# A change to a kernel

A Trainium2 kernel in raw Bass. Each change is traced through the code before it is run; then its result is given, and at the end why.

## The inputs

From the reference program:

~~~python
D_MODEL = 2048
BATCH = 1
SEQ = 256
DEPTH = 1
CHUNK = 64
HEAD_DIM = 64
N_HEADS_SWA = 16
N_KV_SWA = 4
N_HEADS_FOX = 16
WINDOW = 128
WINDOW_CHUNKS = WINDOW // CHUNK
Q_BLOCK = 128
ROPE_THETA = 10000.0
D_FF = 5632
CONV_W = 3
EPS = 1e-5
NEG_INF = -1e30
MIX_WIDTH = (N_HEADS_SWA + N_HEADS_FOX) * HEAD_DIM
SWA_Q = N_HEADS_SWA * HEAD_DIM
SWA_KV = N_KV_SWA * HEAD_DIM
FOX_W = N_HEADS_FOX * HEAD_DIM
IN_SPLITS = (SWA_Q, SWA_KV, SWA_KV, FOX_W, FOX_W, FOX_W, N_HEADS_FOX)
IN_WIDTH = SWA_Q + 2 * SWA_KV + 3 * FOX_W + N_HEADS_FOX
kernel_name = "hymba_swa_sink_fox_convffn"
_drawn_inputs = setup_inputs
def setup_inputs(seed: int = 0) -> dict:
    key = jax.random.key(seed)
    ks = jax.random.split(key, 14)
    f32 = jnp.float32
    x = jax.random.normal(ks[0], (BATCH, SEQ, D_MODEL), f32)
    norm_mix = 1.0 + 0.02 * jax.random.normal(ks[1], (DEPTH, D_MODEL), f32)
    w_in = jax.random.normal(ks[2], (DEPTH, D_MODEL, IN_WIDTH), f32) * D_MODEL ** -0.5
    sinks = 0.5 * jax.random.normal(ks[3], (DEPTH, N_HEADS_SWA), f32)
    b_f = jax.random.uniform(ks[4], (DEPTH, N_HEADS_FOX), f32, 1.0, 5.0)
    w_o = jax.random.normal(ks[5], (DEPTH, MIX_WIDTH, D_MODEL), f32) * MIX_WIDTH ** -0.5
    norm_ffn = 1.0 + 0.02 * jax.random.normal(ks[6], (DEPTH, D_MODEL), f32)
    w_up = jax.random.normal(ks[7], (DEPTH, D_MODEL, 2 * D_FF), f32) * D_MODEL ** -0.5
    conv_w = jax.random.normal(ks[8], (DEPTH, CONV_W, 2 * D_FF), f32) * CONV_W ** -0.5
    conv_b = 0.01 * jax.random.normal(ks[9], (DEPTH, 2 * D_FF), f32)
    w_down = jax.random.normal(ks[10], (DEPTH, D_FF, D_MODEL), f32) * D_FF ** -0.5
    norm_final = 1.0 + 0.02 * jax.random.normal(ks[11], (D_MODEL,), f32)
    return {"x": x, "norm_mix": norm_mix, "w_in": w_in, "sinks": sinks, "b_f": b_f,
            "w_o": w_o, "norm_ffn": norm_ffn, "w_up": w_up, "conv_w": conv_w,
            "conv_b": conv_b, "w_down": w_down, "norm_final": norm_final}
def setup_inputs(seed=0):
    import zlib
    import numpy as np
    out = dict(_drawn_inputs(seed))
    spreads = {}
    factors = {'norm_mix': 5.78, 'sinks': 8.0, 'norm_ffn': 3.85, 'conv_b': 8.0, 'norm_final': 2.909}
    for name, (base, spread) in spreads.items():
        noise = np.random.default_rng([zlib.crc32(name.encode()), seed]).standard_normal(out[name].shape)
        drawn = base * np.exp(spread * noise) if base else spread * noise
        out[name] = __import__('jax').numpy.asarray(drawn.astype(out[name].dtype))
    for name, factor in factors.items():
        out[name] = (out[name] * factor).astype(out[name].dtype)
    return out
~~~

## The kernel

This version passes the check below. Parts that the changes do not touch are left out, as marked.

~~~python
import numpy as np
import concourse.bass as bass
from concourse import mybir
from contextlib import ExitStack
F32 = mybir.dt.float32
R32 = mybir.dt.float32r
ALU = mybir.AluOpType
ACT = mybir.ActivationFunctionType
AX = mybir.AxisListType
P = 128
D = 2048
S = 256
KB = D // P
MT = S // P
HD = 64
NKV = 4
NH = 16
F = 5632
FB = F // P
EPS = 1e-5
QSCALE = HD ** -0.5
COL_QA, COL_KA, COL_VA = 0, 1024, 1280
COL_QF, COL_KF, COL_VF, COL_F = 1536, 2560, 3584, 4608
RING = 4
WARM = 9
WARM_AGAIN = 6
LEAD = 3
TILE = 1024
VA_COLS = 256 + NH
SLOT = 4 * VA_COLS
QUADS = 4
UP_PAIRS = FB // 4
QUAD_STEPS = 8
UP_DVE_STEPS = 10
GROUPS = D // 512
DOWN_TILES = FB // 2
T_QUAD = 8
QUAD_TILES = 16
VALUE_TILES = tuple(range(12, 16))
T_WO = T_QUAD + QUADS * QUAD_TILES
PAIRS = KB // 2
# ... lines 42 to 48 stand in the diff
SUMS_AFTER = ((9, 10, 11, 13, 14, 15, 17, 18, 19, 20), (4, 5, 7, 8, 9, 10, 12, 13, 14, 15))
EXTRA = 2
COMBINE = {0: (0,), 1: (1, 2), 2: (3,), 3: (4,)}
A11, A21, A12, A22 = (0, 0), (0, 1), (1, 0), (1, 1)
S2, S4, S3, S1 = range(4)
def down_plan():
    plan = []
    for g in range(2):
        for i, (half, kt) in enumerate((half, kt) for half in range(2) for kt in PLAIN_KT):
            plan.append((g, "plain", half, kt))
            if i in SUMS_AFTER[g]:
                plan += [(g, "sums", part, SUM_KT[SUMS_AFTER[g].index(i)]) for part in range(4)]
    return plan
DOWN = down_plan()
DOWN_END = len(DOWN)
T_END = T_DOWN + DOWN_END
GROUP_END = [max(t for t, d in enumerate(DOWN) if d[0] == g) + 1 for g in range(2)]
SUMS_END = [max(t for t, d in enumerate(DOWN) if d[0] == g and d[1] == "sums") + 1 for g in range(2)]
def sums_index(t):
    return sum(1 for d in DOWN[:t] if d[1] == "sums" and d[2] == 0)
def raw_slot(t):
    return t % RING if t < 4 * RING else (t - 3 * RING) % (RING + EXTRA)
def raw_before(t):
    return [s for s in range(t) if raw_slot(s) == raw_slot(t)]
def slot_loads(t):
    slot = raw_slot(t)
    return (T_DOWN // RING * 16 + (32 if slot % 2 == 0 else 0) if slot < RING else 0) + 16 * (len(raw_before(t)) + 1)
TSUMS = 2 * len(SUM_KT)
TSUM_TURNS = TSUMS // 2
TURN_DMAS = 10
assert TSUMS % 2 == 0
def turn_tile(turn, k):
    first, last = T_WO + 8, T_DOWN - 2
    return first + (turn * TURN_DMAS + k) * (last - first) // (TSUM_TURNS * TURN_DMAS)
WO_ORDER = [(0, 0), (0, 1), (0, 2), (0, 4), (0, 5), (0, 6), (1, 0), (1, 1), (1, 2), (1, 4),
            (1, 5), (0, 3), (0, 7), (1, 6), (1, 3), (1, 7)] + [(n, p) for n in (2, 3) for p in range(PAIRS)]
WO_LAST = [max(s for s, (g, _) in enumerate(WO_ORDER) if g == n) for n in range(GROUPS)]
WO_FIRST = [min(s for s, (g, _) in enumerate(WO_ORDER) if g == n) for n in range(GROUPS)]
BLOCK = 32
SIDE = P // BLOCK
PARTS_A, PARTS_F, PARTS_Y = 16 * SIDE, 2 * 16 * SIDE, 16 * SIDE
WO_TILES = len(WO_ORDER)
MOVES = {0: (0, 5), 1: (5, 9), 2: (9, 13), 3: (13, SIDE * SIDE)}
SUMS_AHEAD = 6
def step_of(j, v, per, c):
    return j * (2 * per) + (v * per + c)
Y_TURNED = 4
Y_OUT = LEAD + RING
NEXT = QUAD_TILES
PE_SCORES = 13
SOFTMAX = 14
DVE_NORM_A = 15
ACT_EXP = {15: 0, NEXT: 1}
DVE_NORM = {NEXT: 0, NEXT + 1: 1}
TURN_A = NEXT
TURN = {NEXT + 1: 0, NEXT + 2: 1}
# ... lines 105 to 134 left out
def program(nc, x, norm_mix, w_in, sinks, b_f, w_o, norm_ffn, w_up, conv_w, conv_b, w_down, norm_final,
            ident_c, tri_c, mask_b_c, cos_c, sin_c, out):
    ctx = ExitStack()
    with ctx:
# ... lines 139 to 147 left out
        nat = sb("nat", [P, MT, D])
# ... lines 149 to 210 left out
        gfin = sb("gfin", [P, D])
# ... lines 212 to 223 left out
        z_gain = sb("z_gain", [P, MT, 512])
# ... lines 225 to 241 left out
        d_id, d_nrm, d_cnv, d_cst, d_tab, d_gf, d_out = (sem(n) for n in (
            "d_id", "d_nrm", "d_cnv", "d_cst", "d_tab", "d_gf", "d_out"))
# ... lines 244 to 269 left out
        z_s, zsq_s, z_tot, z_root, z_rms, fin_a, fin_d, part_s, last_s = (sem(n) for n in (
            "z_s", "zsq_s", "z_tot", "z_root", "z_rms", "fin_a", "fin_d", "part_s", "last_s"))
# ... lines 272 to 293 left out
        rows = flat[:, D:D + 5 * P].rearrange("p (j n) -> p j n", j=5)
# ... lines 295 to 306 left out
        ss3 = small[:, 8:16].rearrange("p (m g) -> p m g", m=2)
        part3 = small[:, 16:18]
        root3 = small[:, 18:20]
        r3 = small[:, 20:22]
# ... lines 311 to 321 left out
        def _(sp):
            def load_x(c):
                for m in range(MT):
                    sp.dma_start(nat[:, m, c * 512:(c + 1) * 512],
                                 x[0, m * P:(m + 1) * P, c * 512:(c + 1) * 512]).then_inc(d_x[c], 16)
            def load(t, slot, dst, src):
                sp.wait_ge(lo_done, t - (RING - 1))
                sp.dma_start(dst, src).then_inc(d_w[slot], 16)
            def blocks_out(part, q, landed):
                c0, n = quarters[part]
                sp.wait_ge(pt_s, q * 3 + (part + 1))
                for a in range(SIDE):
                    sp.dma_start(flat[:, c0 + a * n * BLOCK:c0 + (a + 1) * n * BLOCK],
                                 prob_t[a * BLOCK:(a + 1) * BLOCK, c0:c0 + n * P].rearrange("p (b x) -> p b x", b=SIDE)).then_inc(landed, 16)
# ... lines 336 to 345 left out
            for kt in range(4):
                va_slot, ka_slot = 2 * kt % RING, (2 * kt + 1) % RING
                if kt == 0:
                    load_x(0)
                    sp.dma_start(rows[0:KB, 0], norm_mix.rearrange("a (b p) -> (a b) p", p=P)).then_inc(d_nrm, 16)
                if 2 * kt >= RING:
                    sp.wait_ge(lo_done, 2 * kt - (RING - 1))
                sp.dma_start(with_gates(raw, va_slot)[:, :, 0:256], win[kt][:, :, COL_VA:COL_VA + 256]).then_inc(d_w[va_slot], 16)
                sp.dma_start(with_gates(raw, va_slot)[:, :, 256:VA_COLS], win[kt][:, :, COL_F:COL_F + NH]).then_inc(d_w[va_slot], 16)
                if 2 * kt >= RING:
                    sp.wait_ge(lo_done, 2 * kt + 1 - (RING - 1))
                sp.dma_start(narrow(raw, ka_slot), win[kt][:, :, COL_KA:COL_KA + 256]).then_inc(d_w[ka_slot], 16)
                if kt < 3:
                    load_x(kt + 1)
            for dst, src in ((cos_t[:], cos_c), (sin_t[:], sin_c), (tri_f[:], tri_c), (mask_b[:], mask_b_c)):
                sp.dma_start(dst, src).then_inc(d_tab, 16)
            def quad(j, attend):
                for n, col in enumerate((COL_QA, COL_KF, COL_QF, COL_VF)):
                    load_unit(j, n, j * 256 + col, attend)
                    if n == 2:
                        sp.wait_ge(nft_out, 16)
                        sp.wait_ge(fcum_s, 1)
                        sp.wait_ge(trig_s, 2)
                        sp.dma_start(key_bias[:, bass.ds(j * 4, 4), P:384],
                                     nft_dram[bass.ds(j * 4, 4)].partition_broadcast(P)).then_inc(d_bias, 16)
            quad(0, False)
            with sp.Fori(1, QUADS) as j:
                quad(j, True)
            def y_out(s):
                if s in WO_LAST:
                    n = WO_LAST.index(s)
                    sp.wait_ge(yturn_s, n + 1)
                    for a in range(SIDE):
                        c0 = n % 2 * 1024 + a * 256
                        sp.dma_start(flat[:, c0:c0 + 256],
                                     prob_t[a * BLOCK:(a + 1) * BLOCK, n % 2 * 1024:(n % 2 + 1) * 1024].rearrange(
                                         "p (b x) -> p b x", b=SIDE)).then_inc(d_y[n % 2], 16)
            def up_loads(j, first):
                for v in range(2):
                    for kt in range(UP_TILES):
                        load(step_of(j, v, UP_TILES, T_UP + kt), kt % RING, wide(raw, kt % RING),
                             wup[kt][:, :, bass.ds(j * 512 + v * F, 512)])
                        if first and v == 0:
                            y_out(WO_TILES + kt - Y_OUT)
            for s, (n, pair) in enumerate(WO_ORDER):
                load(T_WO + s, s % RING, wide(raw, s % RING), wo[pair][:, :, n * 512:(n + 1) * 512])
                attention(s + NEXT, QUADS - 1)
                y_out(s - Y_OUT)
            up_loads(0, True)
            with sp.Fori(1, UP_PAIRS) as j:
                up_loads(j, False)
            for t, (g, kind, part, kt) in enumerate(DOWN):
                if t < RING:
                    sp.wait_ge(lo_done, T_DOWN + t - (RING - 1))
                elif raw_before(t):
                    sp.wait_ge(lo_done, T_DOWN + raw_before(t)[-1] + 1)
                else:
                    sp.wait_ge(glo_s, UP_PAIRS)
                dst = down_raw(t)[:, 0:TILE]
                if kind == "plain" or part == 0:
                    sp.dma_start(dst.rearrange("p (c n) -> p c n", c=2),
                                 wdn[kt][:, :, (2 * g + part) * 512:(2 * g + part + 1) * 512]).then_inc(d_w[raw_slot(t)], 16)
                elif part == 1:
                    sp.dma_start(dst[:, 512:TILE], wdn[kt][:, 1, (2 * g + 1) * 512:(2 * g + 2) * 512]).then_inc(d_w[raw_slot(t)], 16)
                else:
                    j = sums_index(t - part)
# ... lines 412 to 427 stand in the diff
            pool.wait_ge(d_x[1], 32)
            for j in range(3):
                pool.dma_start(rows[0:2 * FB, 1 + j], conv_w[0, j].rearrange("(b p) -> b p", p=P)).then_inc(d_cnv, 16)
            pool.dma_start(rows[0:2 * FB, 4], conv_b.rearrange("a (b p) -> (a b) p", p=P)).then_inc(d_cnv, 16)
            for dst, src in ((nsink[:, 0], sinks[0].partition_broadcast(P)), (nsink[:, 1], sinks[0].partition_broadcast(P)), (bf_b[:], b_f[0].partition_broadcast(P))):
                pool.dma_start(dst, src).then_inc(d_cst, 16)
            for c in range(4):
                pool.wait_ge(d_x[c], 32)
            def weights(j):
                g = j // len(SUM_KT)
                return wdn[SUM_KT[j % len(SUM_KT)]], slice(g * TILE, (g + 1) * TILE), slice(g * TILE + 512, (g + 1) * TILE)
            def one_at_a_time(turn, step, i):
                if 5 * turn + step > 0:
                    pool.wait_ge(t_done[i], 16 * (5 * turn + step))
                pool.wait_ge(mm_done, turn_tile(turn, 2 * step + i))
            def sums_ready(turn):
                for i in range(2):
                    pool.wait_ge(t_done[i], 16 * 5 * (turn + 1))
                    if 2 * turn + i > 0:
                        pool.wait_ge(tsum_s, 2 * turn + i)
                    pool.memset(small[:, 94:95], 0.0).then_inc(tsum_s, 1)
            def weight_sums(turn):
                for i in range(2):
                    j = 2 * turn + i
                    w, both, right = weights(j)
                    one_at_a_time(turn, 0, i)
                    pool.dma_start(t13_dram[j], w[:, 0, both]).then_inc(t_done[i], 16)
                for i in range(2):
                    j = 2 * turn + i
                    w, both, right = weights(j)
                    one_at_a_time(turn, 1, i)
                    pool.dma_start(t42_dram[j], w[:, 1, both]).then_inc(t_done[i], 16)
                for i in range(2):
                    j = 2 * turn + i
                    w, both, right = weights(j)
                    one_at_a_time(turn, 2, i)
                    pool.dma_start(t13_dram[j].rearrange("p (c n) -> p c n", c=2), w[:, :, right],
                                   accum_op=ALU.add).then_inc(t_done[i], 16)
                for i in range(2):
                    j = 2 * turn + i
                    one_at_a_time(turn, 3, i)
                    pool.dma_start(t42_dram[j, :, 512:TILE], t13_dram[j, :, 0:512], accum_op=ALU.add).then_inc(t_done[i], 16)
                for i in range(2):
                    j = 2 * turn + i
                    one_at_a_time(turn, 4, i)
                    pool.dma_start(t42_dram[j, :, 0:512], t42_dram[j, :, 512:TILE], accum_op=ALU.add).then_inc(t_done[i], 16)
                sums_ready(turn)
            def copy_group_a(j):
                pool.tensor_copy(kq[:], kta[:, bass.ds(j, 1), :].rearrange("p a n -> p (a n)"))
                pool.tensor_copy(vq, va[:, :, bass.ds(j * HD, HD)])
                pool.tensor_copy(nsq[:].rearrange("p h g e -> p g e h"),
                                 nsink[:, :, bass.ds(j * 4, 4)].rearrange("p g (e h) -> p g e h", h=2)).then_inc(quad_s, 1)
            pool.wait_ge(nft_s, 1)
            pool.dma_start(nft_dram, nft[:]).then_inc(nft_out, 16)
            pool.wait_ge(fcum_s, 1)
# ... lines 483 to 495 left out
            pool.dma_start(gfin[:], norm_final.partition_broadcast(P)).then_inc(d_gf, 16)
        @block.scalar
        def _(act):
# ... lines 499 to 522 left out
            def square(m):
# ... lines 524 to 527 left out
                st.done(act.activation(flat[:, 0:D], nat[:, m, :], ACT.Square, accum_out=ss1[:, m:m + 1]))
# ... lines 529 to 565 left out
            act.activation(root1, ss1, ACT.Sqrt, bias=eps, scale=1.0 / D).then_inc(rms1_root, 1)
# ... lines 567 to 582 left out
            def attention(s, q):
                if s == SOFTMAX:
                    act.wait_ge(maxa_s, q + 1)
                    for i in range(8):
                        act.activation(prob_a[:, i], sc_a[:, i], ACT.Exp, bias=stat_a[:, 0, i:i + 1],
                                       accum_out=stat_a[:, 1, i:i + 1])
                    act.activation(stat_a[:, 3], stat_a[:, 2], ACT.Exp).then_inc(expa_s, 1)
                if s in ACT_EXP:
                    p = ACT_EXP[s]
                    act.wait_ge(negmax_s, q * 2 + (p + 1))
                    for t, (c0, c1) in enumerate(((0, 128), (128, 384))):
                        for h in range(2):
                            pr = prob_f[:, p, h, c0:c1]
                            ins = act.activation(pr, pr, ACT.Exp, bias=stat_f[:, p, 0, 2 * t + h:2 * t + h + 1],
                                                 accum_out=stat_f[:, p, 1, 2 * t + h:2 * t + h + 1])
# ... lines 598 to 654 left out
            def y_squares(n):
                if n > 0:
                    act.wait_ge(ysq_s, MT * n)
                for m in range(MT):
                    act.wait_ge(y_s, 2 * n + m + 1)
                    act.activation(ysq[:, m], nat[:, m, n * 512:(n + 1) * 512], ACT.Square,
                                   accum_out=ss2[:, m, n:n + 1]).then_inc(ysq_s, 1)
# ... lines 662 to 673 left out
            def root_of_squares(s):
                if s == 1:
                    act.wait_ge(y2_tot, 1)
                    act.activation(root2, tot2, ACT.Sqrt, bias=eps, scale=1.0 / D).then_inc(y2_root, 1)
# ... lines 678 to 733 left out
                up_step(j, 0, False)
                up_step(j, 1, False)
            def squares(n):
                if n > 0:
                    act.wait_ge(zsq_s, n)
                for m in range(MT):
                    act.wait_ge(z_s, 2 * n + (m + 5))
                    ins = act.activation(z_gain[:, m], nat[:, m, n * 512:(n + 1) * 512], ACT.Square,
                                         accum_out=ss3[:, m, n:n + 1])
                ins.then_inc(zsq_s, 1)
            def down_hi(t):
                slot = t % RING
                g, kind, part, kt = DOWN[t]
                c0 = 512 if kind == "sums" and part == 1 else 0
                act.wait_ge(d_w[raw_slot(t)], slot_loads(t))
                act.wait_ge(mm_done, T_DOWN + t - (RING - 1))
                act.activation(hi[:, slot, c0:TILE], down_raw(t)[:, c0:TILE], ACT.Copy).then_inc(hi_done, 1)
            def sums_hi(q):
                act.wait_ge(s_fp, 4 * q + 4)
                act.activation(s_hi[:, q], sums[:, 0:384], ACT.Copy)
                act.activation(g_hi[:, 2 * SUM_KT[q], P:2 * P], sums[:, 384:512], ACT.Copy).then_inc(shi_s, 1)
            last_step = (UP_PAIRS - 1, 1)
            half = SIDE * SIDE // 2
            for t in range(DOWN_END):
                if t == 6:
                    act.activation(small[:, 24:25], eps, ACT.Sqrt)
                if t + LEAD < DOWN_END:
                    down_hi(t + LEAD)
                if t < 2:
                    ins = move_blocks(*last_step, t * half // 2, (t + 1) * half // 2, T_DOWN)
                if t == 1:
                    ins.then_inc(moved_s, 1)
                if t == 1:
                    silu_gate(UP_PAIRS - 1)
                if t in (3, 4):
                    conv_first(*last_step, t - 3)
                if t == 9:
                    gated_hi(UP_PAIRS - 1)
                if 0 < t < GROUP_END[0] - SUMS_AHEAD and DOWN[t + SUMS_AHEAD][:3] == (0, "sums", 0):
                    sums_hi(sums_index(t + SUMS_AHEAD))
                for g in range(2):
                    if t == SUMS_END[g]:
                        act.wait_ge(mm_done, T_DOWN + SUMS_END[g])
                        if g == 0:
                            act.wait_ge(slo_s, len(SUM_KT))
                        act.activation(sums_of[g], p1, ACT.Copy).then_inc(first_s, 1)
                if t == SUMS_END[1]:
                    squares(0)
                if t == SUMS_END[1] + 1:
                    squares(1)
                if t == SUMS_END[1] + 3:
                    squares(2)
            act.wait_ge(part_s, 1)
            for m in range(MT):
                if m == 0:
                    act.wait_ge(z_s, 2 * 3 + 5)
                else:
                    act.wait_ge(last_s, 2)
                z = (nat[:, 0, 3 * 512:D], p8)[m]
                act.activation(gfin[:, m * 512:(m + 1) * 512], z, ACT.Square, accum_out=ss3[:, m, 3:4]).then_inc(zsq_s, 1)
                act.wait_ge(zsq_s, 4 + m)
                act.activation(root3[:, m:m + 1], ss3[:, m, 3:4], ACT.Sqrt, bias=part3[:, m:m + 1],
                               scale=1.0 / D).then_inc(z_root, 1)
                act.wait_ge(z_rms, m + 4)
                for c0, c1 in zip(OUT_CUTS[0:2], OUT_CUTS[1:3]):
                    act.activation(nat[:, m, c0:c1], nat[:, m, c0:c1], ACT.Copy, scale=r3[:, m:m + 1]).then_inc(fin_a, 1)
            act.wait_ge(fin_a, 4)
            act.dma_start(out[0, P:2 * P, OUT_CUTS[1]:OUT_CUTS[2]], nat[:, 1, OUT_CUTS[1]:OUT_CUTS[2]]).then_inc(d_out, 16)
        @block.vector
        def _(dve):
            st = Steps(dve, dve_step)
            def split_lo(t, slot, paired=False):
                dve.wait_ge(hi_done, t + 1)
                if paired:
                    both = side_by_side(slot)
                    dve.tensor_tensor(both[:, :, 1], narrow(raw, slot), both[:, :, 0].bitcast(F32),
                                      ALU.subtract).then_inc(lo_done, 1)
                    return
                n = SLOT if isinstance(t, int) and t < T_QUAD and t % 2 == 0 else TILE
                dve.tensor_tensor(lo[:, slot, 0:n], raw[:, slot, 0:n], hi[:, slot, 0:n].bitcast(F32),
                                  ALU.subtract).then_inc(lo_done, 1)
            def split_lo_part(t, c):
                if c == 3:
                    dve.wait_ge(hi_done, t + 1)
                else:
                    dve.wait_ge(hi_part, 3 * PARTED.index(t) + c + 1)
                ins = dve.tensor_tensor(with_gates(lo, t)[:, c], with_gates(raw, t)[:, c], with_gates(hi, t)[:, c].bitcast(F32),
                                        ALU.subtract)
                ins.then_inc(lo_done if c == 3 else lo_part, 1)
            def input_lo(c):
                dve.wait_ge(xhi, c + 1)
                dve.scalar_tensor_tensor(act_lo[:, c], x_banks[c][:, 0:S], g1[:, c:c + 1],
                                         act_hi[:, c].bitcast(F32), ALU.mult, ALU.subtract).then_inc(xlo, 1)
            dve.memset(small[:, 92:93], 0.0).then_inc(z_s, 4)
            dve.memset(eps, EPS).then_inc(pad_s, 1)
            dve.wait_ge(cst_c, 1)
            for c in range(4):
                input_lo(c)
                if c % 2 == 1:
                    split_lo_part(0, c - 1)
                    split_lo_part(0, c)
            split_lo(1, 1)
            for c in range(4, 8):
                input_lo(c)
            for c in range(4):
                split_lo_part(2, c)
            split_lo(3, 3)
            split_lo(4, 0)
            for c in range(8, 12):
                input_lo(c)
            split_lo(5, 1)
            dve.wait_ge(d_cst, 48)
            dve.tensor_scalar(nsink[:], nsink[:], -1.0, None, ALU.mult).then_inc(nsink_s, 1)
            split_lo(6, 2)
            for c in range(12, 16):
                input_lo(c)
            split_lo(7, 3)
            dve.wait_ge(rms1_root, 1)
            dve.reciprocal(r1c, root1).then_inc(rms1_done, 1)
            dve.wait_ge(rms1_done, 1)
            dve.wait_ge(d_id, 16)
            for m in range(MT):
                dve.tensor_scalar(diag[:, m], ident[:], r1c[:, m:m + 1], None, ALU.mult).then_inc(diag_done, 1)
# ... lines 857 to 862 left out
            def rope(dst, scale):
                st.done(dve.scalar_tensor_tensor(rope_a[:], rope_a[:], scale,
                                                 cos_r[:].unsqueeze(1).broadcast_to([P, 2, S]), ALU.mult, ALU.mult))
                st.done(dve.tensor_tensor(swap[:], swap[:], sin_r[:].unsqueeze(1).broadcast_to([P, 2, S]), ALU.mult))
# ... lines 867 to 870 left out
            for m in range(MT):
                st.done(dve.scalar_tensor_tensor(fg[:, 0, m], pj[:, m, 256:VA_COLS], r1c[:, m:m + 1],
                                                 bf_b[:], ALU.mult, ALU.add))
            st.wait()
            dve.scalar_tensor_tensor(fg[:, 1], fg[:, 0], -1.0, fg[:, 0], ALU.mult, ALU.max).then_inc(f_abs, 1)
# ... lines 876 to 887 left out
            dve.tensor_tensor(cos_r[:], cos_t[:], r1b[:], ALU.mult).then_inc(trig_s, 1)
            dve.tensor_tensor(sin_r[:], sin_t[:], r1b[:], ALU.mult).then_inc(trig_s, 1)
            dve.wait_ge(trig_s, 2)
            def turn_quarters(part):
                c0, n = quarters[part]
                rows = flat[:, c0:c0 + n * P].rearrange("p (k b i) -> p b k i", k=n, b=SIDE)
                cols = prob_t[:, c0:c0 + n * P].rearrange("p (b k i) -> p b k i", k=n, b=SIDE)
                dve.transpose(cols, rows).then_inc(pt_s, 1)
            def attention(s, q):
# ... lines 897 to 905 left out
                for p in range(2) if s == SOFTMAX else ():
# ... lines 907 to 910 left out
                    for t, (c0, c1) in enumerate(((0, 128), (128, 384))):
                        for h in range(2):
                            i = 2 * p + h
                            ins = dve.scalar_tensor_tensor(prob_f[:, p, h, c0:c1], fox_banks[p][h][:, c0:c1],
                                                           fq[:, t, i:i + 1], bias[:, i, c0:c1], ALU.add, ALU.add)
                    ins.then_inc(read_s, 1)
                    dve.wait_ge(read_s, q * 2 + (p + 1))
                    for t, (c0, c1) in enumerate(((0, 128), (128, 384))):
                        ins = dve.tensor_reduce(stat_f[:, p, 0, 2 * t:2 * t + 2], prob_f[:, p, :, c0:c1], AX.X, ALU.max,
                                                negate=True)
                    ins.then_inc(negmax_s, 1)
                if s == DVE_NORM_A:
# ... lines 923 to 927 left out
                    dve.tensor_tensor(prob_a, prob_a, stat_a[:, 4].unsqueeze(2).broadcast_to([P, 8, P]),
                                      ALU.mult).then_inc(proba_s, 1)
                if s == JOIN_VALUES:
                    dve.wait_ge(evac_a, q + 2)
                    for m in range(MT):
                        ins = dve.scalar_tensor_tensor(vf[:, m], pj[:, 2 + m, 0:S], r1c[:, m:m + 1], vf[:, m], ALU.mult, ALU.add)
# ... lines 934 to 937 left out
                if s in DVE_NORM:
# ... lines 939 to 942 left out
                    for t, (c0, c1) in enumerate(((0, 128), (128, 384))):
                        pr = prob_f[:, p, :, c0:c1]
                        ins = dve.tensor_tensor(pr, pr, stat_f[:, p, 2, 2 * t:2 * t + 2].unsqueeze(2).broadcast_to([P, 2, c1 - c0]),
                                                ALU.mult)
# ... lines 947 to 957 left out
            def quad(j, attend):
                for s in range(QUAD_TILES):
                    if s in (8, 12):
                        pair, dst, scale = (1, kf, 1.0) if s == 8 else (0, qf, QSCALE)
                        join_halves(pair, dst, j * 3 + (3 if s == 8 else 4))
                        dve.scalar_tensor_tensor(dst[:], dst[:], scale, r1b[:].unsqueeze(1).broadcast_to([P, 2, S]), ALU.mult,
                                                 ALU.mult).then_inc(kq_s, 1)
# ... lines 965 to 994 left out
            def make_y(n):
                for m in range(MT):
                    cols = nat[:, m, n * 512:(n + 1) * 512]
                    dve.tensor_tensor(cols, wo_banks[n % 2][m], cols, ALU.add).then_inc(y_s, 1)
            def turn_y(n):
                dve.wait_ge(y_s, 2 * n + 2)
                for m in range(MT):
                    rows = nat[:, m, n * 512:(n + 1) * 512].rearrange("p (k i b) -> p b k i", k=4, b=SIDE)
# ... lines 1003 to 1006 left out
            def y_lo_turned(n):
                for b in range(4):
                    k = 4 * n + b
                    dve.wait_ge(yhi_s, k + 1)
                    dve.scalar_tensor_tensor(act_lo[:, k].rearrange("p (a x) -> p a x", a=SIDE),
                                             y_turned[n % 2][:, b], g2[:, k:k + 1],
                                             act_hi[:, k].rearrange("p (a x) -> p a x", a=SIDE).bitcast(F32),
                                             ALU.mult, ALU.subtract).then_inc(ylo_s, 1)
# ... lines 1015 to 1039 left out
            def scale_rows():
                st.wait()
                for pair in range(2):
                    rows = ub[:, 2 * pair:2 * pair + 2, 2:S + 2]
                    dve.tensor_tensor(rows, rows, r2b[:].unsqueeze(1).broadcast_to([P, 2, S]), ALU.mult).then_inc(u_s, 1)
            def conv_rest(j, v, pair):
                for w in range(2 * pair, 2 * pair + 2):
                    dve.wait_ge(c0_s, step_of(j, v, 4, w + 1))
                    st.done(dve.scalar_tensor_tensor(conv_o[:, v, w], ub[:, w, 1:S + 1], tap(1, j * 4 + (w + v * FB)),
                                                     conv_o[:, v, w], ALU.mult, ALU.add))
                st.wait()
                for w in range(2 * pair, 2 * pair + 2):
                    dve.scalar_tensor_tensor(conv_o[:, v, w], ub[:, w, 0:S], tap(0, j * 4 + (w + v * FB)),
                                             conv_o[:, v, w], ALU.mult, ALU.add).then_inc(conv_s, 1)
            def gate(j):
                dve.wait_ge(silu_s, j + 1)
                dve.wait_ge(conv_s, j * 8 + 8)
                dve.tensor_tensor(conv_o[:, 1], conv_o[:, 0], conv_o[:, 1], ALU.mult).then_inc(gated_s, 1)
# ... lines 1058 to 1097 left out
            def down_lo(t):
                slot = t % RING
                g, kind, part, kt = DOWN[t]
                c0 = 512 if kind == "sums" and part == 1 else 0
                dve.wait_ge(hi_done, T_DOWN + t + 1)
                dve.tensor_tensor(lo[:, slot, c0:TILE], down_raw(t)[:, c0:TILE], hi[:, slot, c0:TILE].bitcast(F32),
                                  ALU.subtract).then_inc(lo_done, 1)
            def add_values(q):
                kt = SUM_KT[q]
                blocks = slice(2 * kt, 2 * kt + 2)
                if q > 0:
                    dve.wait_ge(s_fp, 4 * q)
                dve.wait_ge(glo_s, kt // 2 + 1)
                dve.tensor_tensor(whole[:], g_hi[:, blocks].rearrange("p b n -> p (b n)").bitcast(F32),
                                  g_lo[:, blocks].rearrange("p b n -> p (b n)").bitcast(F32), ALU.add).then_inc(s_fp, 1)
                dve.wait_ge(s_fp, 4 * q + 1)
                if q > 0:
                    dve.wait_ge(slo_s, q)
                dve.tensor_tensor(sums[:, 2 * P:4 * P].rearrange("p (a n) -> p a n", a=2),
                                  whole[:, 0:2 * P].rearrange("p (a n) -> p a n", a=2),
                                  whole[:].rearrange("p (b m n) -> p b m n", b=2, m=2)[:, :, 1], ALU.subtract).then_inc(s_fp, 1)
                dve.wait_ge(s_fp, 4 * q + 2)
                dve.tensor_tensor(sums[:, 0:P], sums[:, 2 * P:3 * P], whole[:, 3 * P:4 * P], ALU.add).then_inc(s_fp, 1)
                dve.wait_ge(s_fp, 4 * q + 3)
                dve.tensor_tensor(sums[:, P:2 * P], whole[:, 2 * P:3 * P], sums[:, 0:P], ALU.subtract).then_inc(s_fp, 1)
            def sums_lo(q):
                dve.wait_ge(shi_s, q + 1)
                dve.tensor_tensor(s_lo[:, q], sums[:, 0:384], s_hi[:, q].bitcast(F32), ALU.subtract)
                dve.tensor_tensor(g_lo[:, 2 * SUM_KT[q], P:2 * P], sums[:, 384:512], g_hi[:, 2 * SUM_KT[q], P:2 * P].bitcast(F32),
                                  ALU.subtract).then_inc(slo_s, 1)
            def combine(g, step):
                whole, sums = wholes[g], sums_of[g]
                c11, c21, c12, c22 = [nat[:, m, (2 * g + n) * 512:(2 * g + n + 1) * 512] for n in range(2) for m in range(2)]
                if step == 0:
                    dve.wait_ge(mm_done, T_DOWN + SUMS_END[g])
                    dve.tensor_tensor(c11, p2, c11, ALU.add).then_inc(comb_s, 1)
                    dve.tensor_tensor(c21, p4, c21, ALU.add).then_inc(comb_s, 1)
                    dve.wait_ge(first_s, g + 1)
                    if g == 0:
                        dve.wait_ge(s_fp, 4 * len(SUM_KT))
                    else:
                        dve.wait_ge(comb_s, 8)
                    dve.tensor_tensor(whole[:], p6, sums[:], ALU.subtract).then_inc(comb_s, 1)
                if step == 1:
                    dve.wait_ge(comb_s, 8 * g + 1)
                    dve.tensor_tensor(c11, c11, sums[:], ALU.add).then_inc(z_s, 1)
                    dve.wait_ge(comb_s, 8 * g + 3)
                    dve.wait_ge(z_s, 4 * g + 5)
                    dve.tensor_tensor(sums[:], whole[:], p7, ALU.subtract).then_inc(comb_s, 1)
                if step == 2:
                    dve.tensor_tensor(c12, c12, whole[:], ALU.add).then_inc(comb_s, 1)
                    dve.wait_ge(comb_s, 8 * g + 4)
                    dve.tensor_tensor(c21, c21, sums[:], ALU.subtract).then_inc(z_s, 1)
                if step == 3:
                    dve.wait_ge(comb_s, 8 * g + 4)
                    dve.tensor_tensor(c22, c22, sums[:], ALU.add).then_inc(comb_s, 1)
                    dve.wait_ge(comb_s, 8 * g + 5)
                    dve.tensor_tensor(c12, p5, c12, ALU.add).then_inc(comb_s, 1)
                if step == 4:
                    dve.wait_ge(comb_s, 8 * g + 6)
                    dve.tensor_tensor(c22, p5, c22, ALU.add).then_inc(comb_s, 1)
# ... lines 1159 to 1170 stand in the diff
                    rows = up_banks[1][a * BLOCK:(a + 1) * BLOCK].rearrange("p m (w b i) -> p m w b i", w=4, b=SIDE)[:, :, :, b]
                    dve.tensor_copy(moved[b * BLOCK:(b + 1) * BLOCK, :, a % 2, a // 2::2].rearrange("p w m i -> p m w i"), rows).then_inc(moved_d, 1)
            half = SIDE * SIDE // 2
            dve.wait_ge(mm_done, T_DOWN)
            for t in range(DOWN_END):
                if t == 2:
                    dve.wait_ge(moved_d, half)
                if t == 2:
                    turn_moved(UP_PAIRS - 1, 1)
                if t > 0 and t + SUMS_AHEAD < GROUP_END[0] and DOWN[t + SUMS_AHEAD][:3] == (0, "sums", 0):
                    add_values(sums_index(t + SUMS_AHEAD))
                if t > 0 and t + SUMS_AHEAD - 1 < GROUP_END[0] and DOWN[t + SUMS_AHEAD - 1][:3] == (0, "sums", 0):
                    sums_lo(sums_index(t + SUMS_AHEAD - 1))
                if t + LEAD < DOWN_END:
                    down_lo(t + LEAD)
                if t < 2:
                    move_blocks(half + t * half // 2, half + (t + 1) * half // 2)
                if t == 2:
                    scale_rows()
                if t in (5, 7):
                    conv_rest(UP_PAIRS - 1, 1, (t - 5) // 2)
                if t == 8:
                    gate(UP_PAIRS - 1)
                if t == 10:
                    gated_lo(UP_PAIRS - 1)
                for g in range(2):
                    for step in COMBINE.get(t - SUMS_END[g], ()):
                        combine(g, step)
                if t == GROUP_END[0]:
                    dve.wait_ge(mm_done, T_DOWN + GROUP_END[0])
                    dve.wait_ge(comb_s, 8)
                    for m in range(MT):
                        make_z(1, m)
                if t == DOWN_END - LAST:
                    dve.wait_ge(mm_done, T_END - LAST)
                    dve.wait_ge(comb_s, 16)
# ... lines 1207 to 1233 stand in the diff
                    dve.tensor_scalar(nat[:, 0, c1:D], z_gain[:, 0], r3[:, 0:1], None, ALU.mult).then_inc(fin_d, 1)
                else:
                    dve.scalar_tensor_tensor(nat[:, 1, c1:D], p8, r3[:, 1:2], gfin[:, c1:D], ALU.mult, ALU.mult).then_inc(fin_d, 1)
        @block.tensor
        def _(pe):
            pe.wait_ge(ones_s, 1)
            def warm(count):
                for n in range(count):
                    pe.matmul(pj[:, 2, 0:P], ones[:], ones[:], start=True, stop=True)
            warm(WARM)
            pe.wait_ge(d_id, 16)
            def turn_x_pair(pr):
                pe.wait_ge(d_x[pr // 2], 32)
                for c in (2 * pr, 2 * pr + 1):
                    if c >= 4:
                        pe.wait_ge(xlo, c - 3)
                    for m in range(MT):
                        ins = pe.transpose(x_banks[c][:, m * P:(m + 1) * P], nat[:, m, c * P:(c + 1) * P], ident[:])
                ins.then_inc(x_t, 1)
            for pr in range(2):
                turn_x_pair(pr)
                if pr == 0:
                    pe.wait_ge(d_nrm, 32)
                    pe.transpose(pj[:, 3, 0:2 * KB], rows[0:2 * KB, 0, :], ident[0:2 * KB, 0:2 * KB]).then_inc(cst_t, 1)
            warm(WARM_AGAIN)
            def mm3(dst, a_hi, a_lo, b_hi, b_lo, start=False):
                pe.matmul(dst, a_hi, b_hi, start=start, stop=False, skip_group_check=True)
                pe.matmul(dst, a_hi, b_lo, start=False, stop=False, skip_group_check=True)
                return pe.matmul(dst, a_lo, b_hi, start=False, stop=True, skip_group_check=True)
            def hi2(dst, a_hi, a_lo, b_hi, start=False):
                pe.matmul(dst, a_hi, b_hi, start=start, stop=False, skip_group_check=True)
                pe.matmul(dst, a_lo, b_hi, start=False, stop=False, skip_group_check=True)
            def lo1(dst, a_hi, b_lo):
                return pe.matmul(dst, a_hi, b_lo, start=False, stop=True, skip_group_check=True)
            def features(t, slot, pair, kt, first):
                wh, wl = narrow(hi, slot), narrow(lo, slot)
                pe.wait_ge(hi_done, t + 1)
                for c in range(4):
                    for b in range(2):
                        pe.matmul(pj[:, 2 * pair + b], wh[:, c, b * P:(b + 1) * P], act_both(4 * kt + c),
                                  start=first and c == 0, stop=False, skip_group_check=True)
                    if c == 0:
                        pe.wait_ge(lo_done, t + 1)
                    for b in range(2):
                        ins = pe.matmul(pj[:, 2 * pair + b, 0:S], wl[:, c, b * P:(b + 1) * P], act_hi[:, 4 * kt + c],
                                        start=False, stop=True, skip_group_check=True)
                ins.then_inc(mm_done, 1)
            def tokens(t, slot, kt, first, scores_ready):
                both = side_by_side(slot)
                pe.wait_ge(hi_done, t + 1)
                for c in range(4):
                    for m in range(MT):
                        pe.matmul(pj[:, 2 + m, 0:S], act_lo[:, 4 * kt + c, m * P:(m + 1) * P], both[:, c, 0],
                                  start=first and c == 0, stop=False, skip_group_check=True)
                pe.wait_ge(lo_done, t + 1)
# ... lines 1289 to 1336 left out
            def scores_a():
                for g, chunks, keys in ((0, (0, 3), (0, 128)), (1, (1, 2), (0, 64))):
                    for p in range(2):
                        for c in range(2):
                            for h in range(2):
                                half, c0 = slice(h * HD, (h + 1) * HD), g * 256 + p * P
                                n = 64 if chunks[c] == 0 else P
                                dst = sc_ps[c * 64:c * 64 + 64, h, c0:c0 + P].rearrange("q (b i) -> q i b", b=SIDE)
# ... lines 1345 to 1349 left out
            def scores_fox(p):
                for c0, q0, n in ((0, 0, 128), (128, 128, 256)):
                    for c in range(2):
                        for h in range(2):
                            half = slice(h * HD, (h + 1) * HD)
                            dst = fox_banks[p][h][c * 64:c * 64 + 64, c0:c0 + n].rearrange("q (m b i) -> q m i b", b=SIDE, i=BLOCK)
                            ins = pe.matmul(dst, qf[half, p, q0 + c * 64:q0 + c * 64 + 64],
                                            kf[half, p, 0:n].rearrange("d (m i b) -> d m i b", b=SIDE, i=BLOCK), start=c0 == 0,
# ... lines 1358 to 1386 left out
            def quad(j, attend):
                for s in range(QUAD_TILES):
# ... lines 1389 to 1413 left out
                    elif s == 1:
                        pe.wait_ge(nlf_s, 2)
                        pe.wait_ge(tri_s, 1)
                        for n, c0, c1 in ((0, 0, S), (1, P, S)):
                            ins = pe.matmul(sc_ps[0:NH, 1, c0:c1], fg[:, 5, n], tri_f[:, 0:c1 - c0], start=n == 0,
# ... lines 1419 to 1598 left out
def kernel(**inputs):
# ... lines 1600 to 1606 left out
    result = nc.dram_tensor("result", (1, S, D), F32, kind="ExternalOutput").ap()
    program(nc, *args, result)
    return run_bass_kernel_spmd(nc, [arrays], core_ids=[0]).results[0]["result"]
~~~

## The check

Each version is built for the chip and then run in the instruction-level simulator with its race detector on. The run must end, and the outputs must be finite and agree with the reference within bounds. A version can fail by a data race, a semaphore race, a deadlock, NaN or inf, wrong values, a read of memory that it has not written, or a refusal by the build. The simulator fills memory that was never written with NaN and refuses most reads of bytes that still belong to an earlier tile. The race detector takes semaphore waits and drains, with what follows from them, as order. Queue order serves between TensorE's matmuls and transposes, except in the row-tile case below; on another engine it does not order a compute instruction's write after an earlier compute instruction's read, whatever the distance. It also counts as data races, when nothing orders them, two engines on one PSUM bank and 32-partition quadrant, reads included; two matmuls from different row tiles of one tiling mode into one bank and quadrant; and two Pool instructions in which different Q7 cores both read or both write the same 16 partitions, the cores being counted from each operand's start partition. A wait on an engine's compute instruction covers its earlier compute instructions. Most reads of SBUF or PSUM bytes last written under another tensor's name are refused, padding included.

## Change 1, to the kernel above

~~~diff
--- before.py
+++ after.py
@@ -42,7 +42,7 @@
 T_UP = T_WO + GROUPS * PAIRS
 UP_TILES = 8
 T_DOWN = T_UP + UP_PAIRS * 2 * UP_TILES
-OUT_CUTS = (0, 448, 896, 1536, D)
+OUT_CUTS = (0, 256, 768, 1024, 1536, D)
 LAST = RING
 SUM_KT = tuple(range(4, 14))
 PLAIN_KT = tuple(kt for kt in range(DOWN_TILES) if kt not in SUM_KT)
@@ -412,16 +412,16 @@
                     sp.wait_ge(tsum_s, j + 1)
                     sp.dma_start(dst, (t13_dram, t42_dram)[part - 2][j]).then_inc(d_w[raw_slot(t)], 16)
             for m in range(MT):
-                for k in (2, 0, 1, 3):
+                for k in (2, 0, 3, 1, 4):
                     if k == 1 and m == 1:
                         continue
                     if k < 2:
                         sp.wait_ge(fin_a, 2 * m + k + 1)
                     else:
-                        sp.wait_ge(fin_d, 2 * m + k - 1)
+                        sp.wait_ge(fin_d, 3 * m + k - 1)
                     cols = slice(OUT_CUTS[k], OUT_CUTS[k + 1])
                     sp.dma_start(out[0, m * P:(m + 1) * P, cols], nat[:, m, cols]).then_inc(d_out, 16)
-            sp.wait_ge(d_out, 128)
+            sp.wait_ge(d_out, 160)
         @block.gpsimd
         def _(pool):
             pool.memset(ones[:], 1.0).then_inc(ones_s, 1)
@@ -1159,12 +1159,10 @@
             def make_z(n, m):
                 cols = nat[:, m, n * 512:(n + 1) * 512]
                 dve.tensor_tensor(cols, (p3, p8)[m], cols, ALU.add).then_inc(z_s, 1)
-            def gain(n):
+            def gain(n, m):
                 dve.wait_ge(zsq_s, n + 1)
-                for m in range(MT):
-                    ins = dve.tensor_tensor(nat[:, m, n * 512:(n + 1) * 512], nat[:, m, n * 512:(n + 1) * 512],
-                                            gfin[:, n * 512:(n + 1) * 512], ALU.mult)
-                ins.then_inc(z_rms, 1)
+                return dve.tensor_tensor(nat[:, m, n * 512:(n + 1) * 512], nat[:, m, n * 512:(n + 1) * 512],
+                                         gfin[:, n * 512:(n + 1) * 512], ALU.mult)
             def move_blocks(first, last):
                 for i in range(first, last):
                     a, b = divmod(i, SIDE)
@@ -1207,27 +1205,30 @@
                     dve.tensor_tensor(p8, p8, nat[:, 1, 3 * 512:D], ALU.add).then_inc(seeded_s, 1)
                 if t == SUMS_END[1] + 4:
                     dve.wait_ge(d_gf, 16)
-                    gain(0)
+                    gain(0, 0).then_inc(z_rms, 1)
                 if t == SUMS_END[1] + 5:
-                    gain(1)
+                    gain(1, 0).then_inc(z_rms, 1)
                 if t == SUMS_END[1] + 6:
-                    gain(2)
+                    gain(2, 0).then_inc(z_rms, 1)
                 if t == SUMS_END[1] + 7:
                     dve.tensor_reduce(small[:, 26:28], ss3[:, :, 0:3], AX.X, ALU.add).then_inc(z_tot, 1)
                     dve.wait_ge(z_tot, 1)
                     dve.tensor_scalar(part3, small[:, 26:28], 1.0 / D, EPS, ALU.mult, ALU.add).then_inc(part_s, 1)
             dve.wait_ge(comb_s, 16)
-            c0, c1 = OUT_CUTS[2:4]
             for m in range(MT):
                 if m == 0:
                     dve.wait_ge(last_s, 1)
                     make_z(3, 0)
                     dve.wait_ge(z_s, 2 * 3 + 5)
                     st.done(dve.tensor_tensor(z_gain[:, 0], nat[:, 0, 3 * 512:D], gfin[:, 3 * 512:D], ALU.mult))
+                else:
+                    for n in range(3):
+                        gain(n, 1)
                 dve.wait_ge(z_root, m + 1)
                 dve.reciprocal(r3[:, m:m + 1], root3[:, m:m + 1]).then_inc(z_rms, 1)
                 dve.wait_ge(z_rms, m + 4)
-                dve.tensor_scalar(nat[:, m, c0:c1], nat[:, m, c0:c1], r3[:, m:m + 1], None, ALU.mult).then_inc(fin_d, 1)
+                for c0, c1 in zip(OUT_CUTS[2:4], OUT_CUTS[3:5]):
+                    dve.tensor_scalar(nat[:, m, c0:c1], nat[:, m, c0:c1], r3[:, m:m + 1], None, ALU.mult).then_inc(fin_d, 1)
                 dve.wait_ge(zsq_s, 4 + m)
                 if m == 0:
                     st.wait()
~~~

### Trace

1. The hunks in order.
 - `OUT_CUTS` goes from four column ranges to five: 0-256, 256-768, 768-1024, 1024-1536, 1536-2048.
 - The SP output loop has k order (2, 0, 3, 1, 4), `fin_d` threshold `3 * m + k - 1`, and a last wait on `d_out` of 160. It touches `out`, `nat`, `fin_a`, `fin_d`, `d_out`.
 - `gain(n)` becomes `gain(n, m)`: one row half of `nat`, reading `gfin[:, n * 512:(n + 1) * 512]`, and it returns the instruction instead of incrementing `z_rms`.
 - In the down loop, the three calls become `gain(n, 0).then_inc(z_rms, 1)`.
 - In the tail, for m = 1, `gain(0..2, 1)` runs after all of the m = 0 work. The single DVE scaling splits in two, and `c0, c1 = OUT_CUTS[2:4]` is removed.

2. Do the cuts still cover each row? ACT runs `zip(OUT_CUTS[0:2], OUT_CUTS[1:3])`, giving (0, 256) and (256, 768). DVE runs `zip(OUT_CUTS[2:4], OUT_CUTS[3:5])`, giving (768, 1024) and (1024, 1536). The later lines use `c1:D`. `c1` is now the loop's leftover, 1536, so `nat[:, 0, c1:D]` is 512 wide, as `z_gain[:, 0]` is, and `gfin[:, c1:D]` matches p8's 512. The cover is complete and the shapes agree.

3. The `fin_d` count: DVE makes three increments per m, two in the zip loop and one in the branch. For m = 0 the values are 1, 2, 3; for m = 1 they are 4, 5, 6. SP waits 1, 2, 3 for k = 2, 3, 4 at m = 0, and 4, 5, 6 at m = 1. `fin_a` gives 1, 2 and then 3, 4, and SP waits `2 * m + k + 1`: 1, 2 and then 3. The range k = 1, m = 1 is skipped on SP and sent by ACT after `act.wait_ge(fin_a, 4)` with `OUT_CUTS[1]:OUT_CUTS[2]`, that is 256-768. This agrees.

4. The `d_out` count: SP issues 5 + 4 = 9 and ACT issues 1. Ten DMAs of 16 make 160, which equals the new wait. Does the k order risk a deadlock? Each wait is met by DVE or ACT without anything from SP's output loop, so no cycle appears.

5. `z_rms`: the three `gain(n, 0)` give 1, 2, 3, the reciprocal at m = 0 gives 4, and the one at m = 1 gives 5. ACT's `act.wait_ge(z_rms, m + 4)` sees 4 and 5, as does DVE's. Are the increment-free `gain(n, 1)` finished before ACT scales `nat[:, 1, ...]`? They precede the m = 1 reciprocal on the DVE queue, and a wait on an engine's compute instruction covers its earlier compute instructions. The value 5 therefore covers them, for ACT and for DVE's own scaling of 768-1536.

6. Does `gain(n, 1)` overwrite `nat` before ACT squares it? `squares(n)` increments `zsq_s` on its m = 1 instruction, and `dve.wait_ge(zsq_s, n + 1)` stands in `gain`. That holds for n = 0, 1, 2. The in-place operands are legal SBUF operands of one `tensor_tensor`.

7. Who else touches `gfin`? The Pool DMA fills it, and `dve.wait_ge(d_gf, 16)` precedes all the gains on DVE. But ACT's tail uses it as scratch: `act.activation(gfin[:, m * 512:(m + 1) * 512], z, ACT.Square, accum_out=ss3[:, m, 3:4])`. At m = 0 that overwrites `gfin[:, 0:512]`, and at m = 1 `gfin[:, 512:1024]`. In the version before, every reader of columns 0-1536 came before the `part_s` increment, and ACT passes `act.wait_ge(part_s, 1)` first. Now the m = 1 readers come after `part_s`. The question is what orders them against these two writes.

8. First `gain(0, 1)`, which reads `gfin[:, 0:512]`. ACT's m = 0 Square increments `zsq_s` to 4, ACT waits for it, and its Sqrt makes `z_root` 1. DVE at m = 0 passes `dve.wait_ge(z_root, 1)` and `dve.wait_ge(zsq_s, 4)` before it reaches m = 1. So ACT's write is ordered before this read. There is no race at these columns, but the operand holds the squares of z instead of `norm_final`. On every schedule columns 0-511 of rows 128-255 are multiplied by the wrong numbers.

9. Next `gain(1, 1)`, which reads `gfin[:, 512:1024]`, against ACT's m = 1 Square, which writes exactly those columns. Is the write ordered before the read? The Square would make `zsq_s` 5. Before the read DVE has waited for `zsq_s` at most 4, `z_root` 1, `z_rms` 4, and inside `gain(1, 1)` for `zsq_s` 2. None needs the m = 1 Square.

10. Is the read ordered before the write? Before the m = 1 Square, ACT waits for `part_s` 1, `z_s` 11, `zsq_s` 4, `z_rms` 4 and `last_s` 2. `part_s`, `z_s` 11 and `z_rms` 4 come from DVE instructions that precede `gain(1, 1)`. `last_s` is used in TensorE lines that are left out. Could it carry an order from the gain? `gain(1, 1)` carries no increment, and the next DVE increment after it is the m = 1 reciprocal's, behind `dve.wait_ge(z_root, 2)`. That value comes from ACT after the m = 1 Square itself. So no semaphore can report the gain's completion to anyone before the Square. The hidden lines cannot close it.

11. The two engines are independent queues, and the Trainium skill's architecture overview says that they are parallel and ordered only through semaphores, with unsynchronised access to the same memory a hazard. A DVE read and an ACT write of the same 512 columns on all 128 partitions stand unordered in both directions. That is a data race whichever happens first in time.

12. Remaining places. `gain(2, 1)` reads `gfin[:, 1024:1536]`, which no scratch write reaches. The final `scalar_tensor_tensor` reads `gfin[:, 1536:2048]`, also untouched. `ss3[:, :, 0:3]` is reduced after `gain(2, 0)`, whose wait `zsq_s` 3 is met. `z_gain[:, 0]` is rewritten as before. None of these adds a fault.

13. Weighing: the counts, cuts and DMA totals are consistent. Moving the m = 1 gains past `part_s` collides with ACT's reuse of `gfin`. Two faults follow: the unordered pair on `gfin[:, 512:1024]`, which a race detector sees on every schedule during the run, and the wrong gain in columns 0-511, which a comparison of the finished output would show. The race is expected to be met first, and the forecast is a data race, with wrong values as the second candidate.

Verdict before the run: it fails with a data race (chance of passing: 3 in 100).

### Result

The version failed with a data race.

~~~text
RaceCondition: Single-core race (core 0)
WRITE(gfin_98) without proper synchronization with prior op READ(gfin_98) which is DVE instruction #1021, but this WRITE is only synchronized with DVE instructions through #1016.
Prior Instruction I-4174 : DVE TensorTensor wait:S[zsq_s]>=2 out=[dt.float32@nat_51_set+2560:[[4096, 128], [1, 512]]] in=[dt.float32@nat_51_set+2560:[[4096, 128], [1, 512]], dt.float32@gfin_98_set+512:[[2048, 128], [1, 512]]] op=AluOpType.mult 
Current Instruction I-2746 : ACT Activation wait:S[last_s]>=2 out=[dt.float32@gfin_98_set+512:[[2048, 128], [1, 512]], dt.float32@small_57_set+15:[[96, 128], [1, 1]]] in=[dt.float32@pj_set+1536:[[2048, 128], [1, 512]], 0, 1, 0] func=ActivationFunctionType.Square  update:S[zsq_s]++1
~~~

## Trying a fix

Steps 7 to 10 found this. DVE #1021 is `gain(1, 1)` with `zsq_s` >= 2, reading `gfin` from column 512; the ACT Square, waiting `last_s` >= 2, writes there, ordered only through DVE #1016. Scratch in `z_gain[:, 1]`, which DVE never uses, also cures step 8's overwrite.

~~~diff
--- before.py
+++ after.py
@@ -791,5 +791,5 @@
                     act.wait_ge(last_s, 2)
                 z = (nat[:, 0, 3 * 512:D], p8)[m]
-                act.activation(gfin[:, m * 512:(m + 1) * 512], z, ACT.Square, accum_out=ss3[:, m, 3:4]).then_inc(zsq_s, 1)
+                act.activation(z_gain[:, 1], z, ACT.Square, accum_out=ss3[:, m, 3:4]).then_inc(zsq_s, 1)
                 act.wait_ge(zsq_s, 4 + m)
                 act.activation(root3[:, m:m + 1], ss3[:, m, 3:4], ACT.Sqrt, bias=part3[:, m:m + 1],
~~~

No compute engine writes `gfin` in the printed tail now, so every late gain reads `norm_final`. `z_gain[:, 1]` was last written by `squares(2)`, covered by `zsq_s` 3 through `part_s`; the second Square follows the wait for `zsq_s` 4. DVE's product stays in `z_gain[:, 0]`. No count or space changes. The small risk is a left-out use of `z_gain[:, 1]`, or a later fault that the race hid. Chance of passing: 93 in 100.

The patched version passed the check.

The run confirms that the patched version passes; it was not run on a chip. The patch cures the fault: both Squares keep their results off `gfin`, with no wait added and no part of the change given up. The two Squares now share one scratch half, ordered by the `act.wait_ge(zsq_s, 4 + m)` already there. That DVE "never uses" `z_gain[:, 1]` holds in the printed lines; for the left-out ones it was a guess.

## Why change 1 failed

The deciding rule, from the Trainium skill's architecture overview, is that engines are ordered only by semaphores. Before the change, every read of `gfin` columns 0 to 1535 preceded DVE's `part_s` increment, and ACT's tail waits for `part_s` 1. The second fault has its own rule: order alone does not keep contents, so a read ordered after an overwrite takes the overwriting values. A chip would be harmed: that ordered overwrite alone gives wrong columns 0 to 511 in the last 128 rows.

The trace in hindsight. Steps 9 to 11 decided it. The open doubt about `last_s` in step 10 rested on left-out TensorE lines, yet was closed from printed ones, since the gain carries no increment and the next DVE increment after it, the m = 1 reciprocal's, stands behind `dve.wait_ge(z_root, 2)`. The second fault, in step 8, concerns `gfin[:, 0:512]`; the patched version does not have it, because both Squares now write `z_gain[:, 1]`. The wrong output itself was never shown, as the failing run stopped at the race.

To carry over. When reads of a buffer are moved later past a semaphore increment, look for any write to the buffer that was ordered after those reads only through that increment, such as another engine's reuse of it as scratch, and check both the order and the contents the moved reads will find.
